# A change to a kernel

A Trainium2 kernel in raw Bass. Each change is traced through the code before it is run; then its result is given, and at the end why.

## The inputs

From the reference program:

~~~python
D_MODEL = 1024
BATCH = 1
SEQ = 512
DEPTH = 2
DEC_BATCH = 1
DEC_SEQ = 256
PAST_LEN = 128
N_MEM = 256
EPS = 1e-6
S5_WIDTH = D_MODEL // 2
S5_GROUP = 16
S5_GROUPS = S5_WIDTH // S5_GROUP
S5_STATE = 64
GLA_HEADS = 4
GLA_DV = (D_MODEL // 2) // GLA_HEADS
GLA_DK = GLA_DV // 2
GLA_RANK = 16
GLA_TAU = 16.0
GLA_CHUNK = 64
GLA_QK = GLA_HEADS * GLA_DK
GLA_V = GLA_HEADS * GLA_DV
EV_COLS = S5_WIDTH + 2 * GLA_QK + 2 * GLA_V + 2 * GLA_RANK
EV_SPLITS = (S5_WIDTH, S5_WIDTH + GLA_QK, S5_WIDTH + 2 * GLA_QK,
             S5_WIDTH + 2 * GLA_QK + GLA_V, S5_WIDTH + 2 * GLA_QK + 2 * GLA_V)
DIFF_HEADS = 8
DIFF_DK = 64
DIFF_DV = 2 * DIFF_DK
Q_BLOCK = 128
X_HEADS = 4
X_DH = D_MODEL // X_HEADS
D_FF = 4 * D_MODEL
N_EVEN = (DEPTH + 1) // 2
N_ODD = DEPTH // 2
kernel_name = "hybrid_s5_gla_diffattn_encoder"
~~~

The reference program's inputs, by name, type and shape:

~~~text
x_prompt: float32 [1, 512, 1024]
x_sample: float32 [1, 256, 1024]
mem_prompt: float32 [1, 256, 1024]
mem_sample: float32 [1, 256, 1024]
norm_mix: float32 [2, 1024]
norm_cross: float32 [2, 1024]
norm_mem: float32 [2, 1024]
norm_mlp: float32 [2, 1024]
ev_w_in: float32 [1, 1024, 2080]
ev_w_out: float32 [1, 1024, 1024]
s5_lambda_re: float32 [1, 2, 32, 64]
s5_lambda_im: float32 [1, 2, 32, 64]
s5_log_step: float32 [1, 2, 32]
s5_b_re: float32 [1, 2, 32, 64, 16]
s5_b_im: float32 [1, 2, 32, 64, 16]
s5_c_re: float32 [1, 2, 32, 16, 64]
s5_c_im: float32 [1, 2, 32, 16, 64]
s5_d: float32 [1, 32, 16]
s5_w_glu: float32 [1, 512, 512]
gla_w_gate: float32 [1, 2, 16, 256]
gla_b_gate: float32 [1, 2, 256]
gla_norm: float32 [1, 128]
od_w_in: float32 [1, 1024, 3072]
od_w_out: float32 [1, 1024, 1024]
diff_q_norm: float32 [1, 64]
diff_k_norm: float32 [1, 64]
diff_lambda_q1: float32 [1, 64]
diff_lambda_k1: float32 [1, 64]
diff_lambda_q2: float32 [1, 64]
diff_lambda_k2: float32 [1, 64]
diff_norm: float32 [1, 128]
x_w_q: float32 [2, 1024, 1024]
x_w_kv: float32 [2, 1024, 2048]
x_w_o: float32 [2, 1024, 1024]
x_q_norm: float32 [2, 256]
x_k_norm: float32 [2, 256]
mlp_w1: float32 [2, 1024, 4096]
mlp_w2: float32 [2, 4096, 1024]
~~~

## The kernel

This version passes the check below. Parts that the changes do not touch are left out, as marked.

~~~python
import math
from contextlib import ExitStack
import numpy as np
import concourse.bass as bass
from concourse import mybir
F32 = mybir.dt.float32
F32R = mybir.dt.float32r
U8 = mybir.dt.uint8
ALU = mybir.AluOpType
ACT = mybir.ActivationFunctionType
AX = mybir.AxisListType
P = 128
D = 1024
KT = D // P
TP, TS = 512, 256
T = TP + TS
# ... lines 17 to 25 left out
G, NS, GC = 32, 64, 16
SC = 8
NCH = T // SC
GB = 8
NB = G // GB
LAG = 2 * SC - 1
POS = SC + 2
GH, DK, DV, CH = 4, 64, 128, 64
# ... lines 34 to 37 left out
DIST = 896
# ... lines 39 to 46 left out
    at, out = 0, {}
# ... lines 48 to 52 left out
TAB = {"dist": (0, DIST), "masks": (DIST, 256), "chunkmask": (DIST + 256, 96)}
# ... lines 54 to 56 left out
        self.sem = ctx.enter_context(nc.semaphore(name))
        self.base = 0
    def at(self, n):
        return self.base + n
class Chain:
# ... lines 62 to 66 left out
    def start(self, eng):
        self.eng, self.n = eng, 0
# ... lines 69 to 82 left out
    def close(self):
        self.sig.base += self.n
        self.n = 0
def build(nc, params, x_in, mem_in, wstream, wglr_in, wglu_in, wgate_in, bc_in, tab_in, u_dram, y_dram, out):
    ctx = ExitStack()
    with ctx:
        def sb(name, shape, dt=F32, on=ctx):
            return on.enter_context(nc.sbuf_tensor(name, shape, dt))
# ... lines 91 to 96 left out
        sq = sb("sq", [P, 2, T])
        gains = sb("gains", [P, 8])
        ps = ctx.enter_context(nc.psum_tensor("ps", [P, 8, 512], F32))
        def pcol(name, lo=0, n=None):
            a, w = COLS[name]
            return par[:, a + lo:a + lo + (w if n is None else n)]
        ident, ones, ones64 = pcol("ident"), pcol("ones"), pcol("ones64")
        def banks(b, n=T):
            return ps[:, b:b + 2, :].rearrange("p b n -> p (b n)")[:, 0:n]
# ... lines 106 to 126 left out
        dchain = sig("dchain")
        achain = sig("achain")
        pchain = sig("pchain")
        dve_chain, act_chain, pool_chain = Chain(dchain), Chain(achain), Chain(pchain)
        ev = {n: sig(n) for n in ("ev0", "ev1", "ev2", "ev3", "ev4", "ev5", "ev6", "ev7", "ev8", "ev9", "ev10",
# ... lines 132 to 158 left out
            a.wait_ge(w_loaded[s].sem, i * 8 + 16 * ((state["G"] * UPP + u) // RAW + 1))
# ... lines 160 to 216 left out
        def act_rsqrt(eng, dst, mean, square, src, scale, done=None):
# ... lines 218 to 227 left out
        def act_norm(eng, src, cols=T, ready=None):
# ... lines 229 to 244 left out
        def dve_norm(eng, src, gain, sp_, cols=T):
# ... lines 246 to 263 left out
        def dve_split(eng, src, sp_, cols=T):
# ... lines 265 to 317 left out
                def _(v):
                    dve_chain.start(v)
                    for i, (srcs, gn, dsts) in enumerate(items):
                        v.wait_ge(root_ready.sem, root_ready.at(i + 1))
                        refine(rstd2(i)[:, 0:cols], nt[:, i % 2, 0, 0:cols], nt[:, i % 2, 1, 0:cols])
                        for s, g_, d in zip(srcs, gn, dsts):
                            last = nc.vector.scalar_tensor_tensor(d, s, g_, rstd2(i)[:, 0:cols], ALU.mult, ALU.mult)
                        last.then_inc(normed.sem, 1)
                        if extra is not None:
                            extra(v, i)
                    dve_chain.close()
# ... lines 329 to 334 left out
        with nc.Block() as block:
            @block.sync
            def _(sp):
                sp.dma_start(par[:, :], params).then_inc(loaded.sem, 16)
                sp.dma_start(x[:, :, :], x_in.rearrange("(k p) t -> p k t", p=P)).then_inc(loaded.sem, 16)
                for s in range(RAW):
                    sp.dma_start(raw[:, s, :, :], wstream[s].rearrange("p (k n) -> p k n", k=KT))\
                        .then_inc(w_loaded[s].sem, 16)
                sp.wait_ge(loaded.sem, 32)
            @block.scalar
            def _(a):
                nc.scalar.preload_act_table_set("natural_log_exp_and_others")
            @block.vector
            def _(v):
                v.wait_ge(loaded.sem, 32)
                nc.vector.tensor_scalar(gains[:, 0:1], pcol("dq"), float(64 ** -0.5), None, ALU.mult).then_inc(ev["ev0"].sem, 1)
                nc.vector.tensor_scalar(gains[:, 1:2], pcol("dnorm"), 1.0 - LAMBDA_INIT, None, ALU.mult).then_inc(ev["ev0"].sem, 1)
                nc.vector.tensor_scalar(gains[:, 2:4], pcol("xq0"), 1.0 / 16.0, None, ALU.mult).then_inc(ev["ev0"].sem, 1)
                nc.vector.tensor_scalar(gains[:, 4:6], pcol("xq1"), 1.0 / 16.0, None, ALU.mult).then_inc(ev["ev0"].sem, 1)
                v.wait_ge(ev["ev0"].sem, 4)
        loaded.base += 32
        ev["ev0"].base += 4
        def product_stage(src, kinds, evac, norm=None, cols=T, evac_engine="vector",
# ... lines 358 to 378 left out
            def act_head(a, tile):
                if heads is None:
                    return
                if 0 < tile <= 8 * h_prod and tile % h_per == 0:
# ... lines 383 to 386 left out
                    act_rsqrt(a, rstd[:, 0:cols], mean[:, 0:cols], sq[:, h_per % 2, 0:cols], banks(4, cols), 1.0 / h_width,
                              done=hn_root)
                if tile < 8 * h_prod:
# ... lines 390 to 392 left out
                    nc.scalar.activation(sq[:, tile % h_per, 0:cols], h_tile(tile), ACT.Square).then_inc(hn_square.sem, 1)
            def dve_heads(v):
                if heads is None:
                    return
                for i in range(n_heads):
                    v.wait_ge(hn_root.sem, hn_root.at(i + 1))
                    refine(rstd[:, 0:cols], mean[:, 0:cols], sq[:, h_per % 2, 0:cols])
                    for j in range(h_per):
                        t_ = h_tile(h_per * i + j)
# ... lines 402 to 406 left out
                def _(sp):
                    sp_weights(sp, n * UPP)
                @block.gpsimd
                def _(g):
                    pool_low(g, sp_, n * UPP)
                @block.tensor
                def _(pe):
                    if norm is not None:
                        pe_norm(pe, cols)
                    for g in range(n):
                        pe_product(pe, sp_, kinds[g], g, cols=cols, ready=act_ready if g == 0 else None,
                                   after=lambda i, g=g: pe_head(pe, 8 * g + i))
                    if heads is not None and h_prod == n:
                        pe_head(pe, 8 * n)
                    if pe_post is not None:
                        pe_post(pe, sp_)
# ... lines 423 to 475 left out
        def mlp(layer):
# ... lines 477 to 481 left out
            with nc.Block() as block:
                @block.sync
                def _(sp):
                    sp_weights(sp, 2 * FB * UPP)
                @block.gpsimd
                def _(g):
                    pool_low(g, sp_, 2 * FB * UPP)
# ... lines 489 to 522 left out
                def _(a):
# ... lines 524 to 527 left out
                    def up(i, fb):
                        wait_tile(a, i, fb * 2)
                        nc.scalar.activation(sq[:, i % 2, :], banks(2 * (i % 2)), ACT.Relu).then_inc(hid_free.sem, 1)
# ... lines 531 to 533 left out
                        nc.scalar.activation(ht[:, i % 2, :], sq[:, i % 2, :], ACT.Square).then_inc(hid_made.sem, 1)
# ... lines 535 to 551 left out
        def cross(layer):
# ... lines 553 to 556 left out
            ld = dma["dma0"]
            with nc.Block() as block:
                @block.sync
                def _(sp):
                    sp.dma_start(mem[:, :, :], mem_in.rearrange("(k p) t -> p k t", p=P)).then_inc(ld.sem, 16)
                    sp.wait_ge(ld.sem, ld.at(16))
# ... lines 563 to 584 left out
            with nc.Block() as block:
# ... lines 586 to 623 left out
                def _(v):
# ... lines 625 to 632 left out
                    for h in range(XH):
                        s_ = st[:, h % 2]
# ... lines 635 to 676 left out
        def diff_attention():
            qkv, local = ExitStack(), ExitStack()
            b1, b2, b3 = (sb(n, [P, KT, T], on=qkv) for n in ("dq_sb", "dk_sb", "dv_sb"))
            def evac(a, g, i):
                if g < 2:
                    free(nc.scalar.activation((b1, b2)[g][:, i, :], banks(2 * (i % 2)), ACT.Copy))
                else:
                    s, half = i // 2, i % 2
                    src = banks(2 * half).rearrange("p (j n) -> p j n", j=3)
# ... lines 686 to 699 left out
            with nc.Block() as block:
                @block.sync
                def _(sp):
                    sp.dma_start(dist[:, :], tab_in[:, TAB["dist"][0]:TAB["dist"][0] + DIST]).then_inc(dma["dma0"].sem, 16)
                @block.vector
                def _(v):
                    dve_chain.start(v)
                    nc.vector.tensor_tensor(lam[:, 0:2], pcol("lq"), pcol("lk"), ALU.mult).then_inc(lam_a.sem, 1)
# ... lines 708 to 710 left out
                    def biased(n):
# ... lines 712 to 720 left out
                        for z in range(2):
                            nc.vector.tensor_tensor_reduce(
                                out=sc[:, b, z, 0:keys], in0=ps[:, 2 * b + z, 0:keys], in1=bias[:, h % 2, off:off + keys],
                                scale=1.0, scalar=-3.0e38, op0=ALU.add, op1=ALU.max, accum_out=st[:, b, z:z + 1])\
# ... lines 725 to 728 left out
                    def combined(n):
# ... lines 730 to 736 left out
                        nc.vector.scalar_tensor_tensor(sc[:, b, 0, 0:keys], sc[:, b, 1, 0:keys], st[:, b, 7:8],
                                                       sc[:, b, 0, 0:keys], ALU.mult, ALU.add).then_inc(a_ready.sem, 1)
# ... lines 739 to 745 left out
                def _(g):
                    g.wait_ge(dma["dma0"].sem, dma["dma0"].at(16))
                    for h in range(DH):
                        if h >= 2:
                            g.wait_ge(neg_ready.sem, neg_ready.at(TT * (h - 1)))
                        nc.gpsimd.tensor_scalar(bias[:, h % 2, :], dist[:, :], -float(2.0 ** -(h + 1)), None, ALU.mult)\
                            .then_inc(bias_ready.sem, 1)
                @block.scalar
                def _(a):
                    a.wait_ge(lam_a.sem, lam_a.at(2))
                    nc.scalar.activation(lam[:, 2:4], ps[:, 7, 0:2], ACT.Exp).then_inc(lam_a.sem, 1)
                    def after(n):
# ... lines 758 to 762 left out
                        nc.scalar.activation(at[:, n % 2, 0:nk * P], ps[:, 4 + n % 2, 0:nk * P], ACT.Copy).then_inc(at_ready.sem, 1)
                        if q == TT - 1:
                            a.wait_ge(o_done.sem, o_done.at(n + 1))
                            nc.scalar.activation(b1[:, h, :], banks(6), ACT.Copy).then_inc(o_free.sem, 1)
# ... lines 767 to 778 left out
                def _(pe):
                    pe.wait_ge(lam_a.sem, lam_a.at(1))
                    nc.tensor.matmul(ps[:, 7, 0:2], ones, lam[:, 0:2], start=True, stop=True).then_inc(lam_a.sem, 1)
                    def scores(n):
# ... lines 783 to 786 left out
                        for z in range(2):
                            rows = slice(64 * z, 64 * z + 64)
# ... lines 789 to 832 left out
        def s5_gla():
            outer, local, prep, s5mem = ExitStack(), ExitStack(), ExitStack(), ExitStack()
            b1 = sb("uqk", [P, KT, T], on=outer)
            b2 = sb("vog", [P, KT, T], on=outer)
            lr = sb("lr", [32, T], on=outer)
# ... lines 838 to 840 left out
            S = {n: sm[:, i, :] for i, n in enumerate(names)}
            bbar = sb("bbar", [P, 2, G, GC], on=local)
            cc = sb("cc", [P, 2, G, GC], on=local)
            qf = sb("qf", [P, 2, POS, G], on=local)
            qr = sb("qr", [P, 2, SC, G], on=local)
            pw = sb("pw", [P, 2, SC + 1, G], on=prep)
            wglr = sb("wglr_sb", [P, KT, 32], on=prep)
            bin_ = sb("bin", [P, 2, G, GC], on=prep)
            pc_in, pc_out = ev["ev0"], ev["ev1"]
            ld = dma["dma0"]
            def tt(o, a, b, op):
                dve_chain(nc.vector.tensor_tensor(o, a, b, op))
            def ts(o, a, s1, s2, op0, op1=None):
                dve_chain(nc.vector.tensor_scalar(o, a, s1, s2, op0, op1) if op1 is not None
                          else nc.vector.tensor_scalar(o, a, s1, s2, op0))
            def cmul(dr, di, ar, ai, br, bi, t, conj=False):
                nc.vector.tensor_tensor(t[0], ar, br, ALU.mult)
                nc.vector.tensor_tensor(t[1], ai, bi, ALU.mult)
                nc.vector.tensor_tensor(t[2], ar, bi, ALU.mult)
                dve_chain(nc.vector.tensor_tensor(t[3], ai, br, ALU.mult))
                nc.vector.tensor_tensor(dr, t[0], t[1], ALU.add if conj else ALU.subtract)
                if conj:
                    dve_chain(nc.vector.tensor_tensor(di, t[3], t[2], ALU.subtract))
                else:
                    dve_chain(nc.vector.tensor_tensor(di, t[3], t[2], ALU.add))
            def bc_g(a, n):
                return a.unsqueeze(2).to_broadcast([P, a.shape[1], n])
            def dve_pre(v):
                v.wait_ge(pc_in.sem, pc_in.at(1))
                tt(S["zr"], pcol("lre"), S["step"], ALU.mult)
                tt(S["zi"], pcol("lim"), S["step"], ALU.mult)
                ts(S["kk"], S["zi"], 1.0 / (2 * math.pi), MAGIC, ALU.mult, ALU.add)
                ts(S["kk"], S["kk"], -MAGIC, None, ALU.add)
                dve_chain(nc.vector.scalar_tensor_tensor(S["r"], S["kk"], -TWO_PI_HI, S["zi"], ALU.mult, ALU.add))
                dve_chain(nc.vector.scalar_tensor_tensor(S["r"], S["kk"], -TWO_PI_LO, S["r"], ALU.mult, ALU.add))
                nc.vector.tensor_scalar(S["r"], S["r"], 3.1415925, -3.1415925, ALU.min, ALU.max).then_inc(pc_out.sem, 1)
            def act_pre(a):
                nc.scalar.activation(S["step"], pcol("lstep"), ACT.Exp).then_inc(pc_in.sem, 1)
# ... lines 879 to 882 left out
                nc.scalar.activation(S["sinh"], S["r"], ACT.Sin, scale=0.5).then_inc(pc_in.sem, 1)
            def dve_post(v):
                v.wait_ge(pc_in.sem, pc_in.at(2))
                tmp = [S[f"t{i}"] for i in range(4)]
# ... lines 887 to 898 left out
                v.wait_ge(ld.sem, ld.at(48))
                t3 = [sq[:, i // 2, (i % 2) * 384:(i % 2) * 384 + 256].rearrange("p (g c) -> p g c", c=GC) for i in range(4)]
                for h in range(2):
                    gs = slice(16 * h, 16 * h + 16)
# ... lines 903 to 908 left out
                t4 = [sq[:, i // 2, (i % 2) * 384:(i % 2) * 384 + 4 * G].rearrange("p (n g) -> p n g", g=G) for i in range(4)]
                for n in (1, 2, 4):
                    by = [pw[:, i, n:n + 1, :].to_broadcast([P, n, G]) for i in range(2)]
                    cmul(pw[:, 0, n + 1:2 * n + 1, :], pw[:, 1, n + 1:2 * n + 1, :], pw[:, 0, 1:n + 1, :], pw[:, 1, 1:n + 1, :],
                         by[0], by[1], [q[:, 0:n, :] for q in t4])
                for i in range(2):
                    nc.vector.memset(qf[0:NS, i, SC + 1, :], 0.0)
                    nc.vector.memset(qf[NS:P, i, 0, :], 0.0)
                    nc.vector.tensor_copy(qf[0:NS, i, 0:SC + 1, :], pw[0:NS, i, :, :])
                    for pos in range(1, POS):
# ... lines 919 to 925 stand in the diff
                dve_chain(nc.vector.tensor_scalar(S["p2i"][NS:P], S["p2i"][NS:P], -1.0, None, ALU.mult))
            with nc.Block() as block:
                @block.sync
                def _(sp):
                    sp.dma_start(bin_[:, :, :, :], bc_in[0:2].rearrange("i p (g c) -> p i g c", c=GC)).then_inc(ld.sem, 16)
                    sp.dma_start(cc[:, :, :, :], bc_in[2:4].rearrange("i p (g c) -> p i g c", c=GC)).then_inc(ld.sem, 16)
                    sp.dma_start(wglr[:, :, :], wglr_in).then_inc(ld.sem, 16)
            def evac(a, g, i):
                if g == 0 and i < 4:
# ... lines 935 to 951 left out
            vt = b2[:, 0:4, :].rearrange("p k t -> p (k t)").rearrange("p (j n) -> p j n", n=GH * DV)
            product_stage(x, ["ffff", "ttff"], evac, norm="mix0", evac_engine="scalar", dve_pre=dve_pre,
                          act_pre=act_pre, dve_post=dve_post, pe_post=low_rank)
            ld.base += 48
            pc_in.base += 3
            pc_out.base += 1
            prep.close()
            act = sb("s5act", [P, KT, T], on=local)
            rot = [sb(n, [P, G, NCH], on=s5mem) for n in ("rot_re", "rot_im")]
# ... lines 961 to 1007 stand in the diff
            mt = b1f[:, 2 * GB * P:3 * GB * P].rearrange("p (g c) -> p g c", g=GB)
            rt = act[0:GC, 2:5, :].rearrange("p k t -> p (k t)")[:, 0:GB * LAG * GC]\
                .rearrange("p (g n c) -> p g n c", g=GB, n=LAG)
            dec = act[:, 1, :]
            bp = [act[:, 2 + i, :] for i in range(2)]
            sp_ = [act[:, 4 + i, :] for i in range(2)]
            so = [act[:, 6 + i, :] for i in range(2)]
# ... lines 1015 to 1085 stand in the diff
                        er, ei = rot[0][:, gs, :], rot[1][:, gs, :]
                        v.wait_ge(m_loaded.sem, m_loaded.at(16 * SC))
                        cmul(g3(bp[0]), g3(bp[1]), bur, bui, er, ei, [g3(t_) for t_ in tmpA], conj=True)
                        for i in range(2):
                            nc.vector.tensor_tensor_scan(out=sp_[i][0:NS], data0=dec[0:NS], data1=bp[i][0:NS], initial=0.0,
                                                         op0=ALU.mult, op1=ALU.add)
                            ins = nc.vector.tensor_tensor_scan(out=sp_[i][NS:P, ::-1], data0=dec[NS:P, ::-1],
                                                               data1=bp[i][NS:P, ::-1], initial=0.0, op0=ALU.mult, op1=ALU.add)
                        dve_chain(ins)
                        nc.vector.tensor_tensor(g3(tmpA[0]), g3(sp_[0]), er, ALU.mult)
                        nc.vector.tensor_tensor(g3(tmpA[1]), g3(sp_[1]), ei, ALU.mult)
                        nc.vector.tensor_tensor(g3(tmpA[2]), g3(sp_[0]), ei, ALU.mult)
                        dve_chain(nc.vector.tensor_tensor(g3(tmpA[3]), g3(sp_[1]), er, ALU.mult))
                        for i, op in ((0, ALU.subtract), (1, ALU.add)):
                            o, a_, b_ = g3(so[i]), g3(tmpA[2 * i]), g3(tmpA[2 * i + 1])
                            nc.vector.tensor_tensor(o[0:NS, :, 1:NCH], a_[0:NS, :, 0:NCH - 1], b_[0:NS, :, 0:NCH - 1], op)
                            dve_chain(nc.vector.tensor_tensor(o[NS:P, :, 0:NCH - 1], a_[NS:P, :, 1:NCH], b_[NS:P, :, 1:NCH], op))
# ... lines 1103 to 1110 stand in the diff
                        v.wait_ge(y_e2.sem, y_e2.at(1))
                        ts(t_, t_, 0.5, 0.5, ALU.mult, ALU.add)
                        nc.vector.tensor_tensor(yg, t_, ysb, ALU.mult).then_inc(yg_ready.sem, 1)
# ... lines 1114 to 1136 stand in the diff
                                                        start=True, stop=True)
                        last.then_inc(bu_done.sem, 1)
                        pe.wait_ge(m_loaded.sem, m_loaded.at(16 * SC))
                        pe.wait_ge(st_ready.sem, st_ready.at(1))
                        for g in range(GB):
                            o = banks(4, 1024)[:, g * P:g * P + NCH]
                            nc.tensor.matmul(o, mt[:, g, :], u2[:, g, :], start=True, stop=False)
                            for i in range(2):
# ... lines 1145 to 1167 stand in the diff
            et = sb("glu_t", [P, 2, T], on=glu)
            with nc.Block() as block:
                @block.sync
                def _(sp):
                    sp.dma_start(b1[:, 0:4, :], y_dram.rearrange("(k p) s j -> p k (s j)", p=P)).then_inc(ld.sem, 16)
                    sp.dma_start(wglu[:, :, :], wglu_in).then_inc(ld.sem, 16)
                @block.tensor
                def _(pe):
                    pe.wait_ge(ld.sem, ld.at(32))
                    for o in range(4):
                        if o >= 2:
                            pe.wait_ge(vt_ready.sem, vt_ready.at(o - 1))
# ... lines 1180 to 1184 left out
                        last.then_inc(vt_done.sem, 1)
                @block.scalar
                def _(a):
                    for o in range(4):
                        a.wait_ge(vt_done.sem, vt_done.at(o + 1))
                        if o >= 2:
                            a.wait_ge(st_ready.sem, st_ready.at(o - 1))
                        nc.scalar.activation(et[:, o % 2, :], banks(2 * (o % 2)), ACT.Tanh, scale=0.5).then_inc(vt_ready.sem, 1)
                @block.vector
                def _(v):
                    dve_chain.start(v)
                    for o in range(4):
                        v.wait_ge(vt_ready.sem, vt_ready.at(o + 1))
                        e_ = et[:, o % 2, :]
                        ts(e_, e_, 0.5, 0.5, ALU.mult, ALU.add)
                        nc.vector.tensor_tensor(act[:, o, :].rearrange("p (j s) -> p s j", s=SC),
                                                e_.rearrange("p (s j) -> p s j", s=SC),
                                                b1[:, o, :].rearrange("p (s j) -> p s j", s=SC), ALU.mult).then_inc(st_ready.sem, 1)
                    v.wait_ge(st_ready.sem, st_ready.at(4))
# ... lines 1204 to 1230 left out
            with nc.Block() as block:
                @block.sync
                def _(sp):
                    sp.dma_start(wg[:, :, :], wgate_in).then_inc(ld.sem, 16)
                    lo = TAB["masks"][0]
                    sp.dma_start(masks[:, :], tab_in[:, lo:lo + 2 * P]).then_inc(ld.sem, 16)
                    sp.wait_ge(ld.sem, ld.at(32))
                @block.scalar
                def _(a):
                    nc.scalar.preload_act_table_set("natural_log_exp_and_others")
                @block.gpsimd
                def _(g):
                    nc.gpsimd.memset(gm[:, :, :], 1.0).then_inc(pchain.sem, 1)
                    g.wait_ge(pchain.sem, pchain.at(1))
                    nc.gpsimd.memset(c3(gm[:, 0, :])[:, :, 0:1], 0.0)
                    nc.gpsimd.memset(c3(gm[:, 1, :])[:, :, CH - 1:CH], 0.0)
                    for z in range(2):
                        nc.gpsimd.memset(sprev[z][:, 0 if z == 0 else TP // CH - 1, :], 0.0)
                        nc.gpsimd.memset(sprev[z][:, TP // CH if z == 0 else NC12 - 1, :], 0.0)
                    nc.gpsimd.memset(scT[:, :, :], 0.0).then_inc(pchain.sem, 1)
                    g.wait_ge(pchain.sem, pchain.at(2))
            pchain.base += 2
            ld.base += 32
            for t in range(2):
                for z in range(2):
                    with nc.Block() as block:
                        @block.tensor
                        def _(pe):
# ... lines 1259 to 1266 left out
                            for c in range(NC12):
                                rows = slice(CH * (c % 2), CH * (c % 2) + CH)
# ... lines 1269 to 1275 left out
                        def _(v):
                            dve_chain.start(v)
                            g_, cum, ta, tb = (gt[:, i, :] for i in range(4))
# ... lines 1279 to 1282 left out
                            nc.vector.tensor_tensor(ta, ta, g_, ALU.min).then_inc(e_in.sem, 1)
# ... lines 1284 to 1296 left out
                            nc.vector.tensor_tensor(c3(tb), ends, c3(cum), ALU.subtract).then_inc(d_in.sem, 1)
                            v.wait_ge(d_out.sem, d_out.at(1))
                            nc.vector.tensor_tensor(ko[:, :], b1[:, 6 + t, :], tb, ALU.mult).then_inc(ko_ready.sem, 1)
# ... lines 1300 to 1312 left out
                        def _(a):
                            g_, cum, ta, tb = (gt[:, i, :] for i in range(4))
                            a.wait_ge(e_in.sem, e_in.at(1))
                            nc.scalar.activation(ta, ta, ACT.Exp).then_inc(achain.sem, 1)
                            a.wait_ge(achain.sem, achain.at(1))
                            nc.scalar.activation(ta, ta, ACT.Ln, bias=pcol("one")).then_inc(e_out.sem, 1)
# ... lines 1319 to 1321 left out
                            nc.scalar.activation(g_, ta, ACT.Exp, scale=-1.0 / 16).then_inc(achain.sem, 1)
# ... lines 1323 to 1325 left out
                            nc.scalar.activation(cum, cum, ACT.Exp, scale=1.0 / 16).then_inc(d_out.sem, 1)
                            a.wait_ge(kt_done.sem, kt_done.at(1))
                            nc.scalar.activation(koT.rearrange("p j d -> p (j d)"), banks(2), ACT.Copy).then_inc(kt_ready.sem, 1)
# ... lines 1329 to 1331 left out
                with nc.Block() as block:
                    @block.tensor
                    def _(pe):
                        for hh in range(2):
                            h = 2 * t + hh
                            rows = slice(DK * hh, DK * hh + DK)
# ... lines 1338 to 1359 left out
                    def _(v):
                        for hh in range(2):
                            v.wait_ge(sc_done.sem, sc_done.at(hh + 1))
                            if hh == 1:
                                v.wait_ge(oo_done.sem, oo_done.at(1))
                            for z in range(2):
                                mk = masks[:, P * z:P * z + P].bitcast(mybir.dt.uint32).unsqueeze(1).to_broadcast([P, TT, P])
                                last = nc.vector.copy_predicated(scT[:, z, :].rearrange("p (j i) -> p j i", i=P), mk,
                                                                 banks(2 * z).rearrange("p (j i) -> p j i", i=P))
                            last.then_inc(sc_ready.sem, 1)
                    @block.scalar
                    def _(a):
                        for hh in range(2):
                            a.wait_ge(oo_done.sem, oo_done.at(hh + 1))
                            nc.scalar.activation(act[:, 4 + 2 * t + hh, :], banks(4 + 2 * hh), ACT.Copy)
                for s_ in (sc_done, sc_ready, oo_done):
                    s_.base += 2
            with nc.Block() as block:
                @block.scalar
                def _(a):
                    for h in range(GH):
                        nc.scalar.activation(gt[:, h, :], b2[:, 4 + h, :], ACT.Tanh, scale=0.5).then_inc(e_in.sem, 1)
                @block.vector
                def _(v):
                    dve_chain.start(v)
                    for h in range(GH):
                        v.wait_ge(e_in.sem, e_in.at(h + 1))
                        ts(gt[:, h, :], gt[:, h, :], 0.5, 0.5, ALU.mult, ALU.add)
                        tt(b2[:, 4 + h, :], b2[:, 4 + h, :], gt[:, h, :], ALU.mult)
                    dve_chain.close()
# ... lines 1390 to 1395 left out
                def _(a):
                    nc.scalar.preload_act_table_set("natural_log_exp_and_others")
                    for k in range(4):
                        nc.scalar.activation(b1[:, k, :], act[:, k, :], ACT.Copy)
# ... lines 1400 to 1412 left out
            def _(sp):
                sp.dma_start(out.rearrange("(k p) t -> p k t", p=P), x[:, :, :]).then_inc(dma["dma1"].sem, 16)
                sp.wait_ge(dma["dma1"].sem, dma["dma1"].at(16))
def kernel(**inputs):
# ... lines 1417 to 1431 left out
    for name, src in (("dq", "diff_q_norm"), ("dk", "diff_k_norm")):
# ... lines 1433 to 1457 left out
    ev = w["ev_w_in"][0]
# ... lines 1459 to 1493 left out
~~~

## The check

Each version is built for the chip and then run in the instruction-level simulator with its race detector on. The run must end, and the outputs must be finite and agree with the reference within bounds. A version can fail by a data race, a semaphore race, a deadlock, NaN or inf, wrong values, a read of memory that it has not written, or a refusal by the build. The simulator fills memory that was never written with NaN and refuses most reads of bytes that still belong to an earlier tile.

## Change 1, to the kernel above

~~~diff
--- before.py
+++ after.py
@@ -919,7 +919,9 @@
                         nc.vector.tensor_copy(qf[NS:P, i, pos, :], pw[NS:P, i, SC + 1 - pos, :])
                     nc.vector.tensor_copy(qr[NS:P, i, :, :], pw[NS:P, i, 0:SC, :])
                     for s in range(SC):
-                        nc.vector.tensor_copy(qr[0:NS, i, s, :], pw[0:NS, i, SC - 1 - s, :])
+                        last = nc.vector.tensor_copy(qr[0:NS, i, s, :], pw[0:NS, i, SC - 1 - s, :])
+                dve_chain(last)
+                dve_chain(nc.vector.tensor_scalar(qf[:, 1, :, :], qf[:, 1, :, :], -1.0, None, ALU.mult))
                 cmul(S["p2r"], S["p2i"], S["cos"], S["sin"], S["cos"], S["sin"], tmp)
                 cmul(S["p4r"], S["p4i"], S["p2r"], S["p2i"], S["p2r"], S["p2i"], tmp)
                 cmul(S["p2r"], S["p2i"], S["p4r"], S["p4i"], S["p4r"], S["p4i"], tmp)
@@ -961,47 +963,11 @@
             dd = sb("dd", [GC, G, GC], on=s5mem)
             chunkmask = sb("chunkmask", [P, NCH], on=s5mem)
             ud, yd = dma["dma1"], dma["dma2"]
-            with nc.Block() as block:
-                @block.sync
-                def _(sp):
-                    sp.dma_start(u_dram.rearrange("(k p) s j -> p k (s j)", p=P), b1[:, 0:4, :]).then_inc(ud.sem, 16)
-                    lo = TAB["chunkmask"][0]
-                    sp.dma_start(chunkmask[:, :], tab_in[:, lo:lo + NCH]).then_inc(ld.sem, 16)
-                    sp.wait_ge(ud.sem, ud.at(16))
-                    sp.wait_ge(ld.sem, ld.at(16))
-                @block.scalar
-                def _(a):
-                    nc.scalar.activation(lr[:, :], banks(4)[0:32], ACT.Copy)
-                @block.vector
-                def _(v):
-                    dve_chain.start(v)
-                    tmp = [S[f"t{i}"] for i in range(4)]
-                    nc.vector.memset(rot[0][:, :, 0:1], 1.0)
-                    dve_chain(nc.vector.memset(rot[1][:, :, 0:1], 0.0))
-                    n, pr, pi, nr_, ni_ = 1, S["p2r"], S["p2i"], S["p4r"], S["p4i"]
-                    while n < NCH:
-                        m = min(n, NCH - n)
-                        for g0 in range(0, G, 8 if m > 16 else 16):
-                            w_ = 8 if m > 16 else 16
-                            gs = slice(g0, g0 + w_)
-                            tw = [sq[:, i // 2, (i % 2) * 384:(i % 2) * 384 + w_ * min(m, 32)].rearrange("p (g j) -> p g j", g=w_)
-                                  for i in range(4)]
-                            for m0 in range(0, m, 32):
-                                mm = min(32, m - m0)
-                                cmul(rot[0][:, gs, n + m0:n + m0 + mm], rot[1][:, gs, n + m0:n + m0 + mm],
-                                     rot[0][:, gs, m0:m0 + mm], rot[1][:, gs, m0:m0 + mm],
-                                     bc_g(pr[:, gs], mm), bc_g(pi[:, gs], mm), [q[:, :, 0:mm] for q in tw])
-                        cmul(nr_, ni_, pr, pi, pr, pi, tmp)
-                        pr, pi, nr_, ni_ = nr_, ni_, pr, pi
-                        n *= 2
-                    nc.vector.tensor_tensor(dd[:, :, :], pcol("s5d")[0:GC].unsqueeze(2).to_broadcast([GC, G, GC]),
-                                            ident[0:GC, 0:GC].unsqueeze(1).to_broadcast([GC, G, GC]), ALU.mult)
-                    dve_chain.close()
-            ud.base += 16
-            ld.base += 16
             s5 = ExitStack()
-            u2 = act[:, 0, :].rearrange("p (g j) -> p g j", j=NCH)
-            cl = sb("cl", [P, 2, GB, POS, GC], on=s5)
+            u2b = sb("u_second", [P, T], on=s5)
+            u2s = [a_.rearrange("p (g j) -> p g j", j=NCH) for a_ in (act[:, 0, :], u2b[:, :])]
+            cls = [sb(f"cl{i}", [P, 2, GB, POS, GC], on=s5) for i in range(2)]
+            pool_tmp = sb("pool_tmp", [P, 2, POS, GC], on=s5)
             vv = sb("vv", [P, 2, GB, P], on=s5)
             b1f = b1[:, 0:4, :].rearrange("p k t -> p (k t)")
             vT = b1f[:, 0:2 * GB * P].rearrange("p (i g c) -> p i g c", i=2, g=GB)
@@ -1015,71 +981,152 @@
             tmpA = [rstd[:, :]] + [vv[:, 0, :, :].rearrange("p g c -> p (g c)")[:, 0:T],
                                    vv[:, 1, :, :].rearrange("p g c -> p (g c)")[:, 0:T], sq[:, 0, :]]
             ysb, yg = sq[:, 1, :], rstd[:, :]
+            cl_ready = ev["ev14"]
             (t_v, vt_done, vt_ready, lag_done, rt_ready, m_loaded, bu_done, bu_read, st_ready, y_done, y_ready, y_e, y_e2,
              yg_ready) = (ev[f"ev{i}"] for i in range(14))
             def g3(a):
                 return a.rearrange("p (g j) -> p g j", j=NCH)
+            def dve_prep(v, b):
+                tc = [vT[:, i, :, :].rearrange("p g c -> p (g c)") for i in range(2)]
+                for h in range(2):
+                    hs = slice(GB * b + 4 * h, GB * b + 4 * h + 4)
+                    bb = [bbar[:, i, hs, :].unsqueeze(2).to_broadcast([P, 4, SC, GC]) for i in range(2)]
+                    qq = [qr[:, i, :, hs].rearrange("p n g -> p g n").unsqueeze(3).to_broadcast([P, 4, SC, GC])
+                          for i in range(2)]
+                    ta = [t_[:, 512 * j:512 * j + 4 * P].rearrange("p (g n c) -> p g n c", g=4, n=SC)
+                          for t_ in tc for j in range(2)]
+                    o = [vv[:, i, 4 * h:4 * h + 4, :].rearrange("p g (n c) -> p g n c", n=SC) for i in range(2)]
+                    cmul(o[0], o[1], bb[0], bb[1], qq[0], qq[1], ta)
+                nc.vector.tensor_copy(vv[0:1, 0, 0, 0:1], vv[0:1, 0, 0, 0:1]).then_inc(t_v.sem, 1)
+            def pool_prep(b):
+                for q in range(0, GB, 2):
+                    cb = [cc[:, i, GB * b + q:GB * b + q + 2, :].unsqueeze(2).to_broadcast([P, 2, POS, GC]) for i in range(2)]
+                    qb = [qf[:, i, :, GB * b + q:GB * b + q + 2].rearrange("p n g -> p g n").unsqueeze(3)
+                          .to_broadcast([P, 2, POS, GC]) for i in range(2)]
+                    o = [cls[b % 2][:, i, q:q + 2] for i in range(2)]
+                    for i, op in ((0, ALU.add), (1, ALU.subtract)):
+                        nc.gpsimd.tensor_tensor(o[i], cb[0], qb[i], ALU.mult)
+                        pool_chain(nc.gpsimd.tensor_tensor(pool_tmp[:, :, :, :], cb[1], qb[1 - i], ALU.mult))
+                        pool_chain(nc.gpsimd.tensor_tensor(o[i], o[i], pool_tmp[:, :, :, :], op))
+            def pe_prep(pe, b, y_left):
+                pe.wait_ge(t_v.sem, t_v.at(1))
+                for i in range(2):
+                    for g in range(GB):
+                        last = nc.tensor.transpose(banks(2 * i, 1024)[:, g * P:(g + 1) * P], vv[:, i, g, :], ident)
+                last.then_inc(vt_done.sem, 1)
+                pe.wait_ge(cl_ready.sem, cl_ready.at(1))
+                if y_left:
+                    pe.wait_ge(y_ready.sem, y_ready.at(1))
+                for g in range(GB):
+                    for z in range(2):
+                        rows = slice(NS * z, NS * z + NS)
+                        lo = 0 if z == 0 else 2
+                        for i in range(2):
+                            last = nc.tensor.matmul(banks(4 + 2 * z, 1024)[0:GC, g * P:(g + 1) * P],
+                                                    bbar[rows, i, GB * b + g, :],
+                                                    cls[b % 2][rows, i, g, lo:lo + SC, :].rearrange("p n c -> p (n c)"),
+                                                    start=(i == 0), stop=(i == 1))
+            def act_prep(a):
+                a.wait_ge(vt_done.sem, vt_done.at(1))
+                for i in range(2):
+                    nc.scalar.activation(vT[:, i, :, :].rearrange("p g c -> p (g c)"), banks(2 * i, 1024), ACT.Copy)
+            def load_u(sp, b):
+                src = u_dram[P * b:P * b + P].rearrange("(g c) s j -> s c g j", c=GC)
+                for s in range(SC):
+                    sp.dma_start(u2s[b % 2][GC * s:GC * s + GC], src[s]).then_inc(ld.sem, 16)
+            def close_prep():
+                for s_ in (t_v, vt_done, cl_ready):
+                    s_.base += 1
+                ld.base += 16 * SC
+            with nc.Block() as block:
+                @block.sync
+                def _(sp):
+                    sp.dma_start(u_dram.rearrange("(k p) s j -> p k (s j)", p=P), b1[:, 0:4, :]).then_inc(ud.sem, 16)
+                    lo = TAB["chunkmask"][0]
+                    sp.dma_start(chunkmask[:, :], tab_in[:, lo:lo + NCH]).then_inc(ld.sem, 16)
+                    sp.wait_ge(ud.sem, ud.at(16))
+                    sp.wait_ge(ld.sem, ld.at(16))
+                    ld.base += 16
+                    load_u(sp, 0)
+                    sp.wait_ge(ld.sem, ld.at(16 * SC))
+                @block.scalar
+                def _(a):
+                    nc.scalar.activation(lr[:, :], banks(4)[0:32], ACT.Copy).then_inc(y_ready.sem, 1)
+                    act_prep(a)
+                @block.tensor
+                def _(pe):
+                    pe_prep(pe, 0, True)
+                @block.gpsimd
+                def _(g):
+                    pool_chain.start(g)
+                    pool_prep(0)
+                    nc.gpsimd.tensor_copy(pool_tmp[0:1, 0, 0, 0:1], pool_tmp[0:1, 0, 0, 1:2]).then_inc(cl_ready.sem, 1)
+                    pool_chain.close()
+                @block.vector
+                def _(v):
+                    dve_chain.start(v)
+                    tmp = [S[f"t{i}"] for i in range(4)]
+                    nc.vector.memset(rot[0][:, :, 0:1], 1.0)
+                    dve_chain(nc.vector.memset(rot[1][:, :, 0:1], 0.0))
+                    n, pr, pi, nr_, ni_ = 1, S["p2r"], S["p2i"], S["p4r"], S["p4i"]
+                    while n < NCH:
+                        m = min(n, NCH - n)
+                        tw = [act[:, 2 * i:2 * i + 2, :].rearrange("p k t -> p (k t)")[:, 0:G * m]
+                              .rearrange("p (g j) -> p g j", g=G) for i in range(4)]
+                        cmul(rot[0][:, :, n:n + m], rot[1][:, :, n:n + m], rot[0][:, :, 0:m], rot[1][:, :, 0:m],
+                             bc_g(pr, m), bc_g(pi, m), tw)
+                        cmul(nr_, ni_, pr, pi, pr, pi, tmp)
+                        pr, pi, nr_, ni_ = nr_, ni_, pr, pi
+                        n *= 2
+                    nc.vector.tensor_tensor(dd[:, :, :], pcol("s5d")[0:GC].unsqueeze(2).to_broadcast([GC, G, GC]),
+                                            ident[0:GC, 0:GC].unsqueeze(1).to_broadcast([GC, G, GC]), ALU.mult)
+                    nc.vector.memset(so[0], 0.0)
+                    nc.vector.memset(so[1], 0.0)
+                    v.wait_ge(ud.sem, ud.at(16))
+                    dve_prep(v, 0)
+                    dve_chain.close()
+            ud.base += 16
+            y_ready.base += 1
+            close_prep()
             for b in range(NB):
                 gs = slice(GB * b, GB * b + GB)
+                u2, cl = u2s[b % 2], cls[b % 2]
+                more = b + 1 < NB
                 with nc.Block() as block:
                     @block.sync
                     def _(sp):
-                        src = u_dram[P * b:P * b + P].rearrange("(g c) s j -> s c g j", c=GC)
-                        for s in range(SC):
-                            sp.dma_start(u2[GC * s:GC * s + GC], src[s]).then_inc(ld.sem, 16)
                         sp.wait_ge(rt_ready.sem, rt_ready.at(1))
                         for s in range(SC):
                             sp.dma_start(mt[GC * s:GC * s + GC, :, :],
                                          rt[:, :, SC - 1 - s:2 * SC - 1 - s, :].rearrange("c g t d -> c g (t d)"))\
                                 .then_inc(m_loaded.sem, 16)
+                        if more:
+                            load_u(sp, b + 1)
                         sp.wait_ge(yg_ready.sem, yg_ready.at(1))
                         dst = y_dram[P * b:P * b + P].rearrange("(g c) t j -> t c g j", c=GC)
                         for s in range(SC):
                             sp.dma_start(dst[s], g3(yg)[GC * s:GC * s + GC]).then_inc(yd.sem, 16)
                         sp.wait_ge(yd.sem, yd.at(16 * SC))
+                        if more:
+                            sp.wait_ge(ld.sem, ld.at(16 * SC))
+                    @block.gpsimd
+                    def _(g):
+                        if more:
+                            pool_chain.start(g)
+                            pool_prep(b + 1)
+                            nc.gpsimd.tensor_copy(pool_tmp[0:1, 0, 0, 0:1], pool_tmp[0:1, 0, 0, 1:2]).then_inc(cl_ready.sem, 1)
+                            pool_chain.close()
                     @block.vector
                     def _(v):
                         dve_chain.start(v)
-                        clf = [cl[:, i, :, :, :] for i in range(2)]
-                        tc = [vT[:, 0, :, :].rearrange("p g c -> p (g c)"), vT[:, 1, :, :].rearrange("p g c -> p (g c)")]
-                        def cb(i, h):
-                            return cc[:, i, GB * b + 4 * h:GB * b + 4 * h + 4, :].unsqueeze(2).to_broadcast([P, 4, POS, GC])
-                        def qb(i, h):
-                            return qf[:, i, :, GB * b + 4 * h:GB * b + 4 * h + 4].rearrange("p n g -> p g n").unsqueeze(3)\
-                                .to_broadcast([P, 4, POS, GC])
-                        for h in range(2):
-                            ta = [t_[:, 0:4 * POS * GC].rearrange("p (g n c) -> p g n c", g=4, n=POS) for t_ in tc]
-                            o = [c_[:, 4 * h:4 * h + 4] for c_ in clf]
-                            nc.vector.tensor_tensor(ta[0], cb(0, h), qb(0, h), ALU.mult)
-                            dve_chain(nc.vector.tensor_tensor(ta[1], cb(1, h), qb(1, h), ALU.mult))
-                            dve_chain(nc.vector.tensor_tensor(o[0], ta[0], ta[1], ALU.subtract))
-                            nc.vector.tensor_tensor(ta[0], cb(0, h), qb(1, h), ALU.mult)
-                            dve_chain(nc.vector.tensor_tensor(ta[1], cb(1, h), qb(0, h), ALU.mult))
-                            dve_chain(nc.vector.scalar_tensor_tensor(
-                                o[1].rearrange("p g n c -> p (g n c)"), ta[0].rearrange("p g n c -> p (g n c)"), -1.0,
-                                ta[1].rearrange("p g n c -> p (g n c)"), ALU.mult, ALU.subtract))
-                        for h in range(2):
-                            hs = slice(GB * b + 4 * h, GB * b + 4 * h + 4)
-                            bb = [bbar[:, i, hs, :].unsqueeze(2).to_broadcast([P, 4, SC, GC]) for i in range(2)]
-                            qq = [qr[:, i, :, hs].rearrange("p n g -> p g n").unsqueeze(3).to_broadcast([P, 4, SC, GC])
-                                  for i in range(2)]
-                            ta = [t_[:, 0:4 * P].rearrange("p (g n c) -> p g n c", g=4, n=SC) for t_ in tc]
-                            o = [vv[:, i, 4 * h:4 * h + 4, :].rearrange("p g (n c) -> p g n c", n=SC) for i in range(2)]
-                            for i, (q0, q1, op) in enumerate(((0, 1, ALU.subtract), (1, 0, ALU.add))):
-                                nc.vector.tensor_tensor(ta[0], bb[0], qq[q0], ALU.mult)
-                                dve_chain(nc.vector.tensor_tensor(ta[1], bb[1], qq[q1], ALU.mult))
-                                dve_chain(nc.vector.tensor_tensor(o[i], ta[0], ta[1], op))
+                        lagf = banks(4, 1024)[0:GC].rearrange("c (g n d) -> c g n d", g=GB, n=SC)
+                        lagb = banks(6, 1024)[0:GC].rearrange("c (g n d) -> c g n d", g=GB, n=SC)
+                        nc.vector.tensor_copy(rt[:, :, SC:LAG, :], lagf[:, :, 1:SC, :])
+                        dve_chain(nc.vector.tensor_copy(rt[:, :, 0:SC, :], lagb))
+                        dve_chain(nc.vector.tensor_tensor(rt[:, :, SC - 1, :], rt[:, :, SC - 1, :], lagf[:, :, 0, :], ALU.add))
+                        nc.vector.tensor_tensor(rt[:, :, SC - 1, :], rt[:, :, SC - 1, :], dd[:, gs, :], ALU.add).then_inc(rt_ready.sem, 1)
                         dve_chain(nc.vector.tensor_tensor(g3(dec), bc_g(S["r8"][:, gs], NCH),
                                                           chunkmask[:, :].unsqueeze(1).to_broadcast([P, GB, NCH]), ALU.mult))
-                        nc.vector.memset(so[0], 0.0)
-                        nc.vector.memset(so[1], 0.0).then_inc(t_v.sem, 1)
-                        v.wait_ge(lag_done.sem, lag_done.at(1))
-                        lagf = banks(4, 1024)[0:GC].rearrange("c (g n d) -> c g n d", g=GB, n=SC)
-                        lagb = banks(6, 1024)[0:GC].rearrange("c (g n d) -> c g n d", g=GB, n=SC)
-                        dve_chain(nc.vector.tensor_copy(rt[:, :, 0:SC, :], lagb))
-                        nc.vector.tensor_copy(rt[:, :, SC:LAG, :], lagf[:, :, 1:SC, :])
-                        dve_chain(nc.vector.tensor_tensor(rt[:, :, SC - 1, :], rt[:, :, SC - 1, :], lagf[:, :, 0, :], ALU.add))
-                        nc.vector.tensor_tensor(rt[:, :, SC - 1, :], rt[:, :, SC - 1, :], dd[:, gs, :], ALU.add).then_inc(rt_ready.sem, 1)
                         v.wait_ge(bu_done.sem, bu_done.at(1))
                         bur = banks(0, 1024).rearrange("p (g j) -> p g j", j=P)[:, :, 0:NCH]
                         bui = banks(2, 1024).rearrange("p (g j) -> p g j", j=P)[:, :, 0:NCH]
@@ -1103,8 +1150,10 @@
                             nc.vector.memset(o[0:NS, :, TP // SC:TP // SC + 1], 0.0)
                             last = nc.vector.memset(o[NS:P, :, TP // SC - 1:TP // SC], 0.0)
                         last.then_inc(st_ready.sem, 1)
+                        if more:
+                            dve_prep(v, b + 1)
                         v.wait_ge(y_ready.sem, y_ready.at(1))
-                        t_ = tmpA[1]
+                        t_ = tmpA[3]
                         tt(t_, ysb, ysb, ALU.mult)
                         ts(t_, t_, 0.044715, 1.0, ALU.mult, ALU.add)
                         nc.vector.tensor_tensor(t_, t_, ysb, ALU.mult).then_inc(y_e.sem, 1)
@@ -1114,23 +1163,6 @@
                         dve_chain.close()
                     @block.tensor
                     def _(pe):
-                        pe.wait_ge(t_v.sem, t_v.at(1))
-                        for i in range(2):
-                            for g in range(GB):
-                                last = nc.tensor.transpose(banks(2 * i, 1024)[:, g * P:(g + 1) * P], vv[:, i, g, :], ident)
-                        last.then_inc(vt_done.sem, 1)
-                        for g in range(GB):
-                            for z in range(2):
-                                rows = slice(NS * z, NS * z + NS)
-                                lo = 0 if z == 0 else 2
-                                for i in range(2):
-                                    last = nc.tensor.matmul(banks(4 + 2 * z, 1024)[0:GC, g * P:(g + 1) * P],
-                                                            bbar[rows, i, GB * b + g, :],
-                                                            cl[rows, i, g, lo:lo + SC, :].rearrange("p n c -> p (n c)"),
-                                                            start=(i == 0), stop=(i == 1))
-                        last.then_inc(lag_done.sem, 1)
-                        pe.wait_ge(vt_ready.sem, vt_ready.at(1))
-                        pe.wait_ge(ld.sem, ld.at(16 * SC))
                         for i in range(2):
                             for g in range(GB):
                                 last = nc.tensor.matmul(banks(2 * i, 1024)[:, g * P:g * P + NCH], vT[:, i, g, :], u2[:, g, :],
@@ -1145,23 +1177,23 @@
                                 last = nc.tensor.matmul(o, cl[:, i, g, 1:SC + 1, :].rearrange("p n c -> p (n c)"),
                                                         g3(so[i])[:, g, :], start=False, stop=(i == 1))
                         last.then_inc(y_done.sem, 1)
+                        if more:
+                            pe_prep(pe, b + 1, True)
                     @block.scalar
                     def _(a):
-                        a.wait_ge(vt_done.sem, vt_done.at(1))
-                        a.wait_ge(lag_done.sem, lag_done.at(1))
-                        for i in range(2):
-                            last = nc.scalar.activation(vT[:, i, :, :].rearrange("p g c -> p (g c)"), banks(2 * i, 1024), ACT.Copy)
-                        last.then_inc(vt_ready.sem, 1)
                         a.wait_ge(y_done.sem, y_done.at(1))
                         nc.scalar.activation(g3(ysb), banks(4, 1024).rearrange("p (g j) -> p g j", j=P)[:, :, 0:NCH], ACT.Copy)\
                             .then_inc(y_ready.sem, 1)
                         a.wait_ge(y_e.sem, y_e.at(1))
-                        nc.scalar.activation(tmpA[1], tmpA[1], ACT.Tanh, scale=math.sqrt(2.0 / math.pi)).then_inc(y_e2.sem, 1)
-                for s_ in (t_v, vt_done, vt_ready, lag_done, rt_ready, bu_done, st_ready, y_done, y_ready, y_e, y_e2, yg_ready):
+                        nc.scalar.activation(tmpA[3], tmpA[3], ACT.Tanh, scale=math.sqrt(2.0 / math.pi)).then_inc(y_e2.sem, 1)
+                        if more:
+                            act_prep(a)
+                for s_ in (rt_ready, bu_done, st_ready, y_done, y_ready, y_e, y_e2, yg_ready):
                     s_.base += 1
-                ld.base += 16 * SC
                 m_loaded.base += 16 * SC
                 yd.base += 16 * SC
+                if more:
+                    close_prep()
             s5.close()
             glu = ExitStack()
             wglu = sb("wglu_sb", [P, 4, 512], on=glu)
~~~

### Trace

1. The hunks, in order.
- Hunk 1: `dve_chain(last)` after the `qf`/`qr` copies, then `qf[:, 1]` is negated in place.
- Hunk 2: the setup block moves down. New tensors `u2b`, `cls[0..1]` and `pool_tmp`; `u2s` alternates `act[:, 0]` and `u2b`.
- Hunk 3: new `cl_ready` (`ev14`) and helpers `dve_prep`, `pool_prep`, `pe_prep`, `act_prep`, `load_u`, `close_prep`. The setup block gains the prep of batch 0. The `rot` scratch `tw` moves from `sq` to `act`. The `so` memsets run once. The loop prefetches batch b+1. The waits on `lag_done`, `vt_ready` and the PE's `ld` wait are removed.
- Hunk 4: `dve_prep(v, b + 1)` after `st_ready`; GELU scratch moves from `tmpA[1]` to `tmpA[3]` (`sq[:, 0]`).
- Hunks 5 and 6: transposes (banks 0-3) and lag matmuls (banks 4-7) move to `pe_prep`; `act_prep` comes last on ScalarE; the bases are adjusted.

2. Sizes. T = 768, NCH = 96, GB = 8, NB = 4, POS = 10. `tw[i]` is `act[:, 2i:2i+2]` flattened to 1536 columns and cut to `G * m`. The loop runs n = 1, 2, 4, 8, 16, 32, 64 with m = min(n, 96 - n) = 1, 2, 4, 8, 16, 32, 32. The largest cut is 32·32 = 1024 columns, within 1536. The slice is in bounds. `tw[0]` covers columns 0..1023, which is all of `act[:, 0, :]` (768 columns) and 256 columns of `act[:, 1, :]`.

3. Who else touches `act[:, 0, :]` in the setup block? `u2s[0]` is `act[:, 0, :]`, and `load_u(sp, 0)` issues eight DMAs, `sp.dma_start(u2s[b % 2][GC * s:GC * s + GC], src[s])`, for s = 0..7. They cover partitions 0..127 and all 768 columns. In the same block VectorE runs `cmul(..., tw)`, whose first line `nc.vector.tensor_tensor(t[0], ar, br, ALU.mult)` writes `tw[0]`, and whose fifth line reads it. The trip n = 1 touches columns 0..31, n = 8 touches 0..255, and n = 32 and n = 64 touch all 768. Every trip overlaps the DMA destination.

4. Is there an order between the two? The sync queue waits before `load_u` on `ud.at(16)` and `ld.at(16)`. Both are DMA completions that the sync queue itself started, so neither says anything about VectorE's progress. VectorE waits inside the `rot` loop only on `dchain`. Its `v.wait_ge(ud.sem, ud.at(16))` stands after the loop and concerns the store of `b1`, not the `ld` increments of `load_u`. No semaphore runs from the loop to the sync queue, and VectorE never waits on `ld` in this block. The Trainium skill, "Trainium Architecture — The Big Picture", states that the engines run their own streams and are ordered only through semaphores. The DMA writes and the VectorE writes and reads of `act[:, 0, :]` are therefore unordered on every schedule. If a DMA lands first, a later `cmul` overwrites u of batch 0; if it lands between the write and the read of `t[0]`, `rot` is corrupted. This is a data race in SBUF. The old code kept `tw` in `sq` and loaded `u2` in a later block, which is the separation that was lost.

5. Setup block, semaphores. `ld.base += 16` inside the sync body makes the last wait base+16+128, matching one chunkmask DMA plus eight loads; `close_prep` adds 128. The `ld` waits are full counts of everything in flight: 16 before the loads are issued, then 144. `y_ready` gets one increment from the `lr` copy out of `banks(4)`, and `pe_prep` waits `y_ready.at(1)` before writing banks 4-7, which orders that reuse. `t_v`, `vt_done` and `cl_ready` get one increment and one wait each. The definition of `ev14` lies in lines left out.

6. `dve_prep` scratch. `ta` holds four 512-column pieces in `vT`, which is 2048 columns of `b1[:, 0:4]`. In the setup block the store to `u_dram` reads that range, and `v.wait_ge(ud.sem, ud.at(16))` precedes `dve_prep`. In the loop PE reads `vT` up to `bu_done`, which VectorE has waited for. `act_prep` overwrites `vT` only after `vt_done`, which follows `t_v`, which follows the chained `cmul`. The `t_v` copy of `vv[0:1, 0, 0, 0:1]` follows a chained instruction; the body of `Chain` is left out.

7. Arithmetic of `pool_prep`. With qi' = -qi from hunk 1: i = 0 gives cr·qr + ci·qi' = cr·qr - ci·qi, the old `o[0]`. i = 1 gives cr·qi' - ci·qr = -cr·qi - ci·qr, the old `o[1]`. All GpSimd operands are in SBUF, with three free dimensions. `pool_tmp` is rewritten only after the chained combine has read it. The copy's source `pool_tmp[0:1, 0, 0, 1:2]` was written by the products.

8. Loop trips. For b = 0, 1, 2 the sync queue loads `u2s[(b+1) % 2]` and GpSimd writes `cls[(b+1) % 2]`, while PE reads `u2s[b % 2]` and `cls[b % 2]` for the outputs. For b = 1 the load goes to `act[:, 0]`, last read in block 0 and untouched by `dec`, `bp`, `sp_`, `so` (rows 1 to 7). For b = 3 `more` is false and nothing is prefetched. The lag reads of banks 4-7 precede `rt_ready`, then the `mt` DMAs, then `m_loaded`, which PE waits for before writing bank 4. `pe_prep` writes banks 0-3 after `t_v`, later than the chained `cmul` that reads `bur` and `bui`, and banks 4-7 after `y_ready.at(1)`, the copy out of banks 4-5. VectorE's removed `lag_done` wait and the PE's removed `vt_ready` and `ld` waits now fall on block boundaries; the Trainium skill does not say what a block's end orders, so nothing is concluded from them.

9. `so` zeroed once. The loop writes `o[0:NS, :, 1:NCH]` and `o[NS:P, :, 0:NCH - 1]`, so column 0 and column 95 keep their zeros through all four trips. In the setup block `tw[3]` is `act[:, 6:8]`, the same bytes as `so`; its last read is `t[3]` in the chained last line of `cmul`, ahead of the memsets. `tmpA[3]` is read by the state combine and rewritten by the GELU after `y_ready`, which follows `st_ready` through `y_done`, so that reuse is ordered.

10. Space. Growth per partition is 3072 B (`u2b`), 10240 B (second `cl`) and 1280 B (`pool_tmp`), 14592 B in all. The total cannot be formed from the printed lines.

11. Weighing. The unordered pair of steps 3 and 4, the `load_u(sp, 0)` DMAs against the `tw[0]` accesses in `act[:, 0, :]`, exists on every schedule and sits in the setup block. Wrong values would follow from it but are met later than the detector's report. A refusal for space is possible but is not shown by the printed lines. The forecast is a data race in SBUF in the setup block.

Verdict before the run: it fails with a data race (chance of passing: 3 in 100).

### Result

The version failed with a data race.

~~~text
RaceCondition: Single-core race (core 0)
WRITE(s5act) without proper synchronization with prior op READ(s5act) which is DVE instruction #149, but this WRITE is only synchronized with DVE instructions through #142. The current op is SDMA packets on HWDGE queue of SP (qSPDynamicHW) engines 0,1,2,3,4,5,6,7,8,9,10,11,12,13,14,15 (#17 on engine 0).
Prior Instruction I-1543 : DVE TensorTensor wait:S[dchain]>=43 out=[dt.float32@rot_re_set+1:[[3072, 128], [96, 32]]] in=[dt.float32@s5act_set:[[6144, 128], [1, 32]], dt.float32@s5act_set+1536:[[6144, 128], [1, 32]]] op=AluOpType.subtract 
Current Instruction I-1422 :  SP DMACopy wait:S[dma0]>=64 out=[dt.float32@s5act_set:[[6144, 16], [96, 8], [1, 96]]] in=[dt.float32@u_scratch_set:[[768, 16], [12288, 8], [1, 96]]] queue=qSPDynamicHW mode=Copy oob_is_err=True cce_op=AluOpType.bypass single_packet=False ant_dge_precooked=True  update:S[dma0]+=16
~~~

## Trying a fix

Steps 3 and 4 found this fault: the message's SP DMACopy I-1422 (wait `dma0` >= 64) is a `load_u(sp, 0)` write, and I-1543, DVE #149, is the subtract that reads `tw[0]` and `tw[1]` in `s5act`. Batch 0 needs a destination outside `tw`; `u2b` is one.

~~~diff
--- before.py
+++ after.py
@@ -966,5 +966,5 @@
             s5 = ExitStack()
             u2b = sb("u_second", [P, T], on=s5)
-            u2s = [a_.rearrange("p (g j) -> p g j", j=NCH) for a_ in (act[:, 0, :], u2b[:, :])]
+            u2s = [a_.rearrange("p (g j) -> p g j", j=NCH) for a_ in (u2b[:, :], act[:, 0, :])]
             cls = [sb(f"cl{i}", [P, 2, GB, POS, GC], on=s5) for i in range(2)]
             pool_tmp = sb("pool_tmp", [P, 2, POS, GC], on=s5)
~~~

With `u2b` first, the setup loads touch no byte of `act`. Batch 1 is loaded into `act[:, 0, :]` inside the loop, where VectorE uses only rows 1 to 7, and batch 3 reuses it after batch 1's matmuls. Sizes, semaphore counts and allocations stay the same. The remaining risk is a second fault in the prefetch, or at a block boundary that now stands in for a removed wait; the recount of banks and scratch shows none. Chance of passing: 88 in 100.

The patched version passed the check.

The pass confirms that swapping the two views ends the reported race, and it shows no second fault; the patched version was not run on a chip. The patch cures the fault: the setup loads share no byte with `tw`, and no wait was added. It gives up nothing of the change: the setup load still has no order against the `rot` loop and needs none, and the prefetch and the two `u` buffers stay. The code shows no other place to mend.

## Why change 1 failed

The rule comes from the Trainium skill, "Trainium Architecture — The Big Picture": engines are ordered only by semaphores, and no printed semaphore leads from the `rot` loop to the sync queue.

In the original kernel `u2` was also `act[:, 0, :]`, but `tw` lay in `sq` and the load stood in a later block.

On a chip a later `cmul` could overwrite u, or a load could replace `t[0]` before its read (not run).

The trace in hindsight. Steps 3 and 4 decided it and hold.

Step 1 misplaces some removals: the PE's waits on `vt_ready` and `ld` go in hunk 5 and ScalarE's wait on `lag_done` goes in hunk 6. Only VectorE's wait on `lag_done` goes in hunk 3. Step 8 is right in "last read in block 0" for the failing version; in the patched version the two buffers trade places, and `act[:, 0]` is first loaded in the loop block b = 0.

The first run already settles the space doubt of step 10 and the existence of `ev14`, since the build succeeded. Steps 5 and 6 rested on left-out lines (`ev14`, `Chain`), and step 8 left block ends open; the patched version passes with the reuse across blocks in place.

To carry over. When a prefetch DMA moves into an earlier block, or a scratch buffer moves to another tensor, expand both views to partitions and columns. Where they overlap within one block, look for semaphores that order the DMA against the uses of the scratch, directly or through another engine.
